# A change to a kernel

A Trainium2 kernel in raw Bass. Each change is traced through the code before it is run; then its result is given, and at the end why.

## The inputs

From the reference program:

~~~python
D_MODEL = 1024
BATCH = 1
SEQ = 2048
DEPTH = 2
DEC_BATCH = 8
DEC_SEQ = 1
PAST_LEN = 2048
PAGE_SIZE = 128
D_MIX = D_MODEL
A_HEADS = 8
A_KV_HEADS = 2
A_HEAD_DIM = 64
A_GROUP = A_HEADS // A_KV_HEADS
A_WIDTH = A_HEADS * A_HEAD_DIM
KV_WIDTH = A_KV_HEADS * A_HEAD_DIM
WINDOW = 128
BLOCK = 128
ROPE_THETA = 10000.0
B_WIDTH = D_MIX // 4
B_HEAD_DIM = 64
B_HEADS = B_WIDTH // B_HEAD_DIM
DECAY_LORA = 32
AAA_LORA = 32
B_SHIFT = 3 * B_WIDTH + DECAY_LORA + AAA_LORA
LNX_EPS = 1e-5 * 8 ** 2
C_WIDTH = D_MIX - A_WIDTH - B_WIDTH
C_BLOCKS = 4
C_BLOCK_DIM = C_WIDTH // C_BLOCKS
CONV_W = 4
LRU_C = 8.0
EPS = 1e-6
IN_SIZES = (A_WIDTH, KV_WIDTH, KV_WIDTH, A_WIDTH, B_SHIFT, B_WIDTH, C_WIDTH, C_WIDTH)
P_IN = sum(IN_SIZES)
IN_OFFSETS = tuple(int(o) for o in np.cumsum(IN_SIZES)[:-1])
B_OFFSETS = (B_WIDTH, 2 * B_WIDTH, 3 * B_WIDTH, 3 * B_WIDTH + DECAY_LORA)
kernel_name = "hymba_swa_rwkv7_rglru_step"
~~~

The reference program's inputs, by name, type and shape:

~~~text
x_prompt: float32 [1, 2048, 1024]
x_sample: float32 [8, 1, 1024]
c_prompt: float32 [1, 1024]
c_sample: float32 [8, 1024]
cache_swa_k: float32 [2, 8, 128, 2, 64]
cache_swa_v: float32 [2, 8, 128, 2, 64]
state_rwkv_shift: float32 [2, 8, 832]
state_rwkv_wkv: float32 [2, 8, 4, 64, 64]
state_lru_conv: float32 [2, 8, 3, 256]
state_lru_h: float32 [2, 8, 256]
norm_pre: float32 [2, 1024]
norm_post: float32 [2, 1024]
w_mod: float32 [2, 1024, 3072]
b_mod: float32 [2, 3072]
w_in: float32 [2, 1024, 2880]
w_out: float32 [2, 1024, 1024]
attn_sinks: float32 [2, 8]
rwkv_mu: float32 [2, 832]
rwkv_w0: float32 [2, 256]
rwkv_w_up: float32 [2, 32, 256]
rwkv_a0: float32 [2, 256]
rwkv_a_up: float32 [2, 32, 256]
rwkv_k_k: float32 [2, 256]
rwkv_k_a: float32 [2, 256]
rwkv_r_k: float32 [2, 4, 64]
rwkv_lnx_w: float32 [2, 256]
rwkv_lnx_b: float32 [2, 256]
lru_conv_w: float32 [2, 4, 256]
lru_conv_b: float32 [2, 256]
lru_gate_a_w: float32 [2, 4, 64, 64]
lru_gate_a_b: float32 [2, 256]
lru_gate_x_w: float32 [2, 4, 64, 64]
lru_gate_x_b: float32 [2, 256]
lru_lambda: float32 [2, 256]
~~~

## The kernel

This version passes the check below. Parts that the changes do not touch are left out, as marked.

~~~python
from contextlib import ExitStack
import numpy as np
import concourse.bass as bass
from concourse import mybir
ALU = mybir.AluOpType
ACT = mybir.ActivationFunctionType
F32 = mybir.dt.float32
BF16 = mybir.dt.bfloat16
AX_X = mybir.AxisListType.X
P = 128
D = 1024
KC = D // P
SEQ = 2048
NT = SEQ // P
DEPTH = 2
B = 8
HD = 64
HALF = HD // 2
HEADS = 8
KV = 2
CH = 64
NCH = P // CH
PAIRS = 2
U = PAIRS * NCH
LORA = 32
SHIFT = 832
PAST = 2048
SCALE = HD ** -0.5
EPS = 1e-6
LNX_EPS = 64e-5
LRU_C = 8.0
DECAY = float(np.exp(-0.5))
NEG = -1e30
PIN = 2880
C_R, C_K, C_V, C_WA, C_KA, C_Q, C_XC, C_VA, C_GB, C_GC, C_GA = (
    0, 256, 512, 768, 832, 960, 1472, 1728, 1856, 2112, 2368)
PRM = {}
# ... lines 38 to 41 left out
NPRM = sum(n for _, n in PRM.values())
CST = {}
for _name, _n in (("ident", 128), ("ones", 128), ("mst", 128), ("ms", 128), ("mit", 128), ("reset", 256)):
    CST[_name] = (sum(n for _, n in CST.values()), _n)
NCST = sum(n for _, n in CST.values())
DCST = {}
for _name, _n in (("perm", 128), ("stack", 64), ("rowb", 8), ("cos", 1), ("sin", 1)):
    DCST[_name] = (sum(n for _, n in DCST.values()), _n)
NDCST = sum(n for _, n in DCST.values())
def DONE(n):
    return n + 2
def BEFORE(n):
    return n + 1
def STEP(n, k, per):
    return n * per + (per + k)
class Link:
    def __init__(self, eng, sem, per):
        self.eng, self.sem, self.per, self.k, self.base = eng, sem, per, 0, 0
    def start(self, n):
        self.k, self.base = 0, n * self.per
    def __call__(self, ins):
        self.k += 1
        ins.then_inc(self.sem, 1)
        self.eng.wait_ge(self.sem, self.base + self.k)
    def end(self):
        assert self.k == self.per, (self.sem, self.k, self.per)
def over(ap, axis, count):
    v = ap.unsqueeze(axis)
    shape = list(v.shape)
    shape[axis] = count
    return v.to_broadcast(shape)
TILE_SEMS = """x_squared rms_root xn_ready xT_lo xT_hi hT_lo hT_hi
# ... lines 74 to 76 left out
 xv_mm xv_out xcT_mm xcb_ready conv_ready lru_mm gates_ready lru_exps lru_t lru_root h_ready yC_ready
 gbc_mm gbc_out gbcT_mm gates_T ga_mm ga_out
 rope_ready qT_mm kT_mm qT_ready kT_ready qbd
 s0_mm s1_mm neg0 neg1 es0 es1 exp0 exp1 pT0_mm pT1_mm pT0_act pT0_dve pT1_act pT1_dve pv_mm yA_tm yAT_mm yA_ready window_moved
 u_out y_mm y_sq y_root yn_ready ynT_mm yB_ready ytm_ready
 s_mm o0_mm o1_mm o_squared o_root o_ready""".split()
TILE_STEPS = {"inv_mm": 5, "inv_act": 5, "inv_dve": 4, "q_mm5": 5, "q_dve": 4, "rh_ready": 2, "rh_mm": 2, "u_mm": 2,
              "u_act": 2, "s_ready": 2}
ACT_SEMS = """rms_root hT_lo x_squared rk_out vwk_out pB_ready q_out xv_out tw_ready sgw_ready a_ready xcb_ready kknorm
 exps_ready gbc_out inv_act bt_out gates_T gates_ready lru_exps qT_ready kT_ready lru_root ga_out es0 es1 exp0 exp1
 u_act pT0_act pT1_act y_sq y_root yA_ready o_squared o_root""".split()
PE_SEMS = [k for k in TILE_SEMS + list(TILE_STEPS) if k.endswith("_mm") or k in ("xT_lo", "xT_hi", "q_mm5")]
DVE_SEMS = [k for k in TILE_SEMS + list(TILE_STEPS) if k not in PE_SEMS and k not in ACT_SEMS]
PE_STEPS = """ssq_mm proj_mm perm_mm lora_mm kk_mm lru_mm bonus_mm sa_mm vb_mm sr_mm s_mm mean_mm var_mm pt_mm pv_mm o_mm
 ossq_mm""".split()
ACT_STEPS = """root silu tw sig w kknorm gates lru_exps lru_root exp yroot oroot""".split()
DVE_STEPS = """sq ms h proj xs u kksq bonus_in skk vdiag bonus qrows s_new sr y neg ysq lru_t var pd h_new pt ys osq oms""".split()
SAMPLE_SEMS = ("pe", "act", "dve", "x_s", "in_small", "kv_in", "stored")
def AT(step, l):
    steps = next(x for x in (PE_STEPS, ACT_STEPS, DVE_STEPS) if step in x)
    return l * len(steps) + steps.index(step) + 1
DCHUNKS = [(128 * j, 128) for j in range(6)] + [(C_WA, 64), (C_KA, 128)] + [(C_Q + 128 * j, 128) for j in range(4)] + \
    [(C_XC, 128), (C_XC + 128, 128), (C_VA, 128), (C_GB, 128), (C_GB + 128, 128), (C_GC, 128), (C_GC + 128, 128)] + \
    [(C_GA + 128 * j, 128) for j in range(4)]
DGROUPS = ((C_R, 512, (0, 1, 2, 3)), (C_V, 448, (4, 5, 6, 7)), (C_Q, 512, (8, 9, 10, 11)), (C_XC, 384, (12, 13, 14)),
           (C_GB, 512, (15, 16, 17, 18)), (C_GA, 512, (19, 20, 21, 22)))
MODG = 3 * D // 512
ROWS = MODG + len(DGROUPS) + 2
DVE_X = 5
DVE_T, DVE_L, DVE_D, YVAR, OVAR = 38, 13, 49, 29, 36
def program(nc, d):
    with ExitStack() as ctx:
        def sb(name, shape, dt=F32):
            return ctx.enter_context(nc.sbuf_tensor(name, shape, dt))
        def sem(name):
            return ctx.enter_context(nc.semaphore(name))
# ... lines 113 to 138 left out
        RA = sb("RA", [P, 2048])
        RB = sb("RB", [P, 1024])
        small = sb("small", [P, 64])
        tw = sb("tw", [2 * LORA, P])
        W1 = sb("W1", [P, 4, 256])
# ... lines 144 to 150 left out
        G = sb("G", [P, 3, 512])
        Q = sb("Q", [P, U, CH])
        RH = sb("RH", [P, PAIRS, HD])
        Ub = sb("Ub", [P, PAIRS, HD])
        S = sb("S", [P, 2, PAIRS, HD])
# ... lines 156 to 159 left out
        xsT = sb("xsT", [P, KC, B])
        sgw, cum, cx, Em = (W1[:, k, :] for k in range(4))
        Ex = cx
        Nbd = W1[:, 0:2, :].rearrange("p a (b c) -> p (a b) c", c=P)
        NTbd = W1[:, 2:4, :].rearrange("p a (b c) -> p (a b) c", c=P)
        Qbd = NTbd
        av, kkv, kmod, tmp = (W2[:, k, :] for k in range(4))
        btk = W2[:, 0:2, :].rearrange("p a (b c) -> p (a b) c", c=P)
        ktk = W2[:, 2:4, :].rearrange("p a (b c) -> p (a b) c", c=P)
        ytm = W2[:, 0, :].rearrange("p (u v) -> p u v", v=HD)
        qT = stA[:, :].rearrange("p (c t) -> p c t", c=4)
        G2T, G3T, G4T = (G[:, k, :].rearrange("p (u c) -> p u c", c=P) for k in range(3))
        xr = G[:, 0:2, :].rearrange("p a b -> p (a b)")
# ... lines 173 to 177 left out
        PT = RB[:, :].rearrange("p (f s q) -> p f s q", f=2, q=P)
        rot = RB[:, 0:640]
        s = {k: sem("s_" + k) for k in TILE_SEMS + list(TILE_STEPS)}
        smp = {k: sem("d_" + k) for k in SAMPLE_SEMS}
        L = {k: sem("l_" + k) for k in (
            "const", "prm", "win", "wout", "wmod0", "wmod1", "wmod2", "mod_mm", "modT_mm", "row_mm", "row_out", "silu_c", "mod_out", "gpc", "gp_mm",
            "gp_out", "sp1", "sp2", "sp3", "cleared", "cast", "state", "x_in", "rope_in", "xr_in", "y_out",
            "dve_t", "dve_x", "act_t", "dve_l", "act_l", "zeros", "layer_end", "dve_d")}
        at = [0]
        def view(n, *shape):
            v = RA[:, at[0]:at[0] + n]
            at[0] += n
            if len(shape) == 2:
                v = v.rearrange("p (a b) -> p a b", b=shape[1])
            elif len(shape) == 3:
                v = v.rearrange("p (a b c) -> p a b c", b=shape[1], c=shape[2])
            return v
# ... lines 195 to 221 left out
        def dcon(name):
            o, n = DCST[name]
            return dcst[:, o:o + n]
        wmod = [v.rearrange("p (k c) -> p k c", c=P) for v in (RA[:, 0:1024], RA[:, 1024:2048], RB[:, :])]
        wmod_in = [L["wmod0"], L["wmod1"], L["wmod2"]]
        def par(name, rows=P):
            o, n = PRM[name]
            return prm[0:rows, o:o + n]
        def con(name):
            o, n = CST[name]
            return cst[:, o:o + n]
# ... lines 233 to 235 left out
        PS = {k: ctx.enter_context(nc.psum_tensor(k, [P, 512], F32))
              for k in ("G0", "G1", "M0", "M1", "M2", "M3", "M4", "M5")}
        G0, G1, M0, M1, M2, M3, M4, M5 = PS["G0"], PS["G1"], PS["M0"], PS["M1"], PS["M2"], PS["M3"], PS["M4"], PS["M5"]
# ... lines 239 to 241 left out
            sp.sem_inc(L["y_out"], 16)
            sp.sem_inc(L["state"], 16)
# ... lines 244 to 250 left out
                def rows(x, i):
                    return x[bass.ds(i * P, P), :]
                def load(i, n):
                    sp.dma_start(xa[:, :], rows(src, i)).then_inc(L["x_in"], 16)
                    sp.wait_ge(s["rope_ready"], BEFORE(n))
                    sp.dma_start(rope[:, :], d["rope"][i]).then_inc(L["rope_in"], 16)
                def residual_and_store(i, n):
                    sp.wait_ge(s["y_mm"], DONE(n))
                    sp.dma_start(xr, rows(src, i)).then_inc(L["xr_in"], 16)
                    sp.wait_ge(s["o_ready"], DONE(n))
                    sp.dma_start(rows(dst, i), ob).then_inc(L["y_out"], 16)
# ... lines 262 to 305 left out
        def _(pe):
# ... lines 307 to 309 left out
            def T(out, in_, rows=P):
                return nc.tensor.transpose(out, in_, ident[0:rows, 0:rows])
            def fill(out, col, width, ks):
                for k in ks:
                    last = mm(out[:, 0:width], hT[:, k, :], Win[:, k, col:col + width], start=k == 0, stop=k == KC - 1)
                return last
            with pe.Fori(0, DEPTH) as l:
                def to_channels(group, row, out, rows, chunks):
                    pe.wait_ge(L["row_out"], l * ROWS + (row + 1))
                    for start, width, column in chunks:
                        last = mm(out[0:width, column:column + rows], rowbuf[group % 2][0:rows, start:start + width],
                                  ident[0:rows, 0:rows], start=True, stop=True)
                    return last
                def mod_channels(g):
                    return to_channels(g, g, M0, 1 + B, [(P * j, P, 9 * (4 * g + j)) for j in range(4)])
# ... lines 325 to 344 left out
                def x_lo(m):
                    pe.wait_ge(s["xn_ready"], DONE(m))
                    pe.wait_ge(s["gbc_out"], BEFORE(m))
                    for k in range(4):
                        last = T(G0[:, P * k:P * k + P], xn[:, P * k:P * k + P])
                    last.then_inc(s["xT_lo"], 1)
                def x_hi(m):
                    pe.wait_ge(s["pT0_act"], BEFORE(m))
                    for k in range(4, 8):
                        last = T(M3[:, P * (k - 4):P * (k - 4) + P], xn[:, P * k:P * k + P])
                    last.then_inc(s["xT_hi"], 1)
                def fill_rk(m):
                    pe.wait_ge(s["hT_lo"], DONE(m))
                    pe.wait_ge(s["hT_hi"], DONE(m))
                    fill(G0, C_R, 512, range(KC)).then_inc(s["rk_mm"], 1)
                def fill_vwk(m):
                    pe.wait_ge(s["yA_tm"], BEFORE(m))
                    fill(G1, C_V, 448, range(KC)).then_inc(s["vwk_mm"], 1)
                def channels_rk(m):
                    pe.wait_ge(s["rk_out"], DONE(m))
                    pe.wait_ge(s["ytm_ready"], BEFORE(m))
                    for k in range(4):
                        last = T(M2[:, P * k:P * k + P], stA[:, P * k:P * k + P])
                    last.then_inc(s["rkT_mm"], 1)
                def channels_vw(m):
                    pe.wait_ge(s["vwk_out"], DONE(m))
                    pe.wait_ge(s["yB_ready"], BEFORE(m))
                    T(M3[:, 0:P], stB[:, 0:P])
                    T(M3[:, P:2 * P], stB[:, P:2 * P])
                    T(M3[0:64, 2 * P:3 * P], stB[:, 256:320]).then_inc(s["vwT_mm"], 1)
                def tile(n, ahead):
                    pe.wait_ge(s["xs_ready"], DONE(n))
                    pe.wait_ge(s["pT1_dve"], BEFORE(n))
                    T(M1[:, 0:P], xs[:, 4, :])
                    T(M1[:, P:2 * P], xs[:, 5, :]).then_inc(s["vbT_mm"], 1)
                    pe.wait_ge(s["tw_ready"], DONE(n))
                    pe.wait_ge(s["pT1_act"], BEFORE(n))
# ... lines 382 to 385 left out
                    pe.wait_ge(s["pB_ready"], DONE(n))
                    mm(M2[:, 0:256], ones, tmp, start=True, stop=True).then_inc(s["kksum_mm"], 1)
                    fill(G0, C_Q, 512, range(KC)).then_inc(s["q_mm"], 1)
                    fill(G1, C_XC, 384, range(KC)).then_inc(s["xv_mm"], 1)
                    pe.wait_ge(s["q_out"], DONE(n))
                    fill(G0, C_GB, 512, range(KC)).then_inc(s["gbc_mm"], 1)
                    pe.wait_ge(s["xv_out"], DONE(n))
                    pe.wait_ge(s["o_ready"], BEFORE(n))
# ... lines 394 to 396 left out
                    pe.wait_ge(s["kknorm"], DONE(n))
                    mm(M2[:, 256:512], ones, bonv[:, :], start=True, stop=True).then_inc(s["bonus_mm"], 1)
                    pe.wait_ge(s["bd_ready"], DONE(n))
                    pe.wait_ge(s["a_ready"], DONE(n))
                    pe.wait_ge(s["vst_ready"], DONE(n))
                    pe.wait_ge(s["s_ready"], STEP(n, 0, 2))
                    def gram(out, a, b):
                        for u in range(U):
                            last = mm(out[:, P * u:P * u + P], a[:, u, :], b[:, u, :], start=True, stop=True)
                        return last
                    gram(M0, bti, kap).then_inc(s["g1T_mm"], 1)
                    gram(M1, kap, bti).then_inc(s["g1_mm"], 1)
                    gram(M3, kti, kap).then_inc(s["g2T_mm"], 1)
                    pe.wait_ge(s["xcb_ready"], DONE(n))
                    gram(M4, bti, rti).then_inc(s["g3T_mm"], 1)
                    gram(M5, kti, rti).then_inc(s["g4T_mm"], 1)
                    pe.wait_ge(s["ntn_ready"], DONE(n))
                    def squares(level):
                        for u in range(U):
                            last = mm(M0[:, P * u:P * u + P], NTbd[:, u, :], Nbd[:, u, :], start=True, stop=True)
                        if level < 5:
                            for u in range(U):
                                last = mm(M1[:, P * u:P * u + P], Nbd[:, u, :], NTbd[:, u, :], start=True, stop=True)
                        last.then_inc(s["inv_mm"], 1)
                    def multiply(level):
                        pe.wait_ge(s["inv_act"], STEP(n, level, 5))
                        if level > 1:
                            pe.wait_ge(s["q_dve"], STEP(n, level - 1, 4))
                        for u in range(U):
                            last = mm(M2[:, CH * u:CH * u + CH], Nbd[:, u, :], Q[:, u, :], start=True, stop=True)
                        last.then_inc(s["q_mm5"], 1)
                    squares(1)
                    pe.wait_ge(s["g_ready"], DONE(n))
                    for u in range(U):
                        T(M3[:, P * u:P * u + P], bti[:, u, :])
                    for u in range(U):
                        last = T(M4[:, P * u:P * u + P], kti[:, u, :])
                    last.then_inc(s["btT_mm"], 1)
                    fill(G1, C_GA, 512, range(0, 2))
                    pe.wait_ge(s["bonus_out"], DONE(n))
                    multiply(1)
                    pe.wait_ge(s["inv_dve"], STEP(n, 1, 4))
                    squares(2)
                    pe.wait_ge(s["conv_ready"], DONE(n))
                    pe.wait_ge(s["bt_out"], DONE(n))
                    for k in range(4):
                        last = mm(M3[:, P * k:P * k + P], gatew[:, k, :], lu[:, k % 2, :], start=True, stop=True)
                    last.then_inc(s["lru_mm"], 1)
                    pe.wait_ge(s["gbc_out"], DONE(n))
                    for k in range(4):
                        last = T(M4[:, P * k:P * k + P], stA[:, P * k:P * k + P])
                    last.then_inc(s["gbcT_mm"], 1)
                    fill(G1, C_GA, 512, range(2, 4))
                    multiply(2)
                    pe.wait_ge(s["inv_dve"], STEP(n, 2, 4))
                    squares(3)
                    fill(G1, C_GA, 512, range(4, 6))
                    pe.wait_ge(s["rope_ready"], DONE(n))
                    pe.wait_ge(s["gates_ready"], DONE(n))
                    for k in range(4):
                        last = T(M3[:, P * k:P * k + P], qk[:, P * k:P * k + P])
                    last.then_inc(s["qT_mm"], 1)
                    pe.wait_ge(s["gates_T"], DONE(n))
                    T(M4[:, 0:P], qk[:, 512:640]).then_inc(s["kT_mm"], 1)
                    multiply(3)
                    pe.wait_ge(s["inv_dve"], STEP(n, 3, 4))
                    squares(4)
                    fill(G1, C_GA, 512, range(6, 8)).then_inc(s["ga_mm"], 1)
                    def scores(j, ma, mb):
                        for g, m in ((0, ma), (1, mb)):
                            mm(m[:, :].rearrange("p (c k) -> p c k", c=2), identb[:, :], over(mk[:, :], 1, 2),
                               start=True, stop=False, skip_group_check=True)
                            for c in range(2):
                                last = mm(m[:, 256 * c:256 * c + 256], qT[HD * g:HD * g + HD, 2 * j + c, :],
                                          kT[HD * g:HD * g + HD, :], start=False, stop=True, skip_group_check=True)
                        return last
                    multiply(4)
                    pe.wait_ge(s["inv_dve"], STEP(n, 4, 4))
                    squares(5)
                    pe.wait_ge(s["qT_ready"], DONE(n))
                    pe.wait_ge(s["kT_ready"], DONE(n))
                    scores(0, M3, M4).then_inc(s["s0_mm"], 1)
                    multiply(5)
                    def probs(j, ma, mb):
                        for f, m in ((0, ma), (1, mb)):
                            for k in range(4):
                                last = T(m[:, P * k:P * k + P], Pm[:, j, k, P * f:P * f + P])
                        return last
                    def values(j):
                        for k in range(4):
                            g = k % 2
                            for f in range(2):
                                last = mm(G1[:, HD * (4 * j + k):HD * (4 * j + k) + HD], PT[:, f, k, :],
                                          Vt[:, f, HD * g:HD * g + HD], start=f == 0, stop=f == 1)
                        return last
                    def right_side(m):
                        prev = S[:, m % 2]
                        for p in range(PAIRS):
                            u = NCH * p + m
                            mm(M5[:, HD * p:HD * p + HD], kap[:, u, :], prev[:, p, :], start=True, stop=False)
                            last = mm(M5[:, HD * p:HD * p + HD], G2T[:, u, :], Vst[:, u, :], start=False, stop=True)
                        last.then_inc(s["rh_mm"], 1)
                    def solve(m):
                        pe.wait_ge(s["rh_ready"], STEP(n, m + 1, 2))
                        for p in range(PAIRS):
                            u = NCH * p + m
                            last = mm(M5[:, P + HD * p:P + HD * p + HD], Qbd[:, u, :], RH[:, p, :], start=True, stop=True)
                        last.then_inc(s["u_mm"], 1)
                    def next_state(m):
                        prev = S[:, m % 2]
                        pe.wait_ge(s["u_act"], STEP(n, m + 1, 2))
                        for p in range(PAIRS):
                            u = NCH * p + m
                            o = M5[:, 256 + HD * p:256 + HD * p + HD]
                            mm(o, ident, prev[:, p, :], start=True, stop=False)
                            mm(o, btk[:, u, :], Ub[:, p, :], start=False, stop=False)
                            last = mm(o, ktk[:, u, :], Vst[:, u, :], start=False, stop=True)
                        return last
                    def outputs(m):
                        prev = S[:, m % 2]
                        for p in range(PAIRS):
                            u = NCH * p + m
                            o = M2[:, HD * u:HD * u + HD]
                            mm(o, rti[:, u, :], prev[:, p, :], start=True, stop=False)
                            mm(o, G3T[:, u, :], Ub[:, p, :], start=False, stop=False)
                            last = mm(o, G4T[:, u, :], Vst[:, u, :], start=False, stop=True)
                        return last
                    pe.wait_ge(L["zeros"], l + 1)
                    right_side(0)
                    scores(1, M0, M1).then_inc(s["s1_mm"], 1)
                    pe.wait_ge(s["qbd"], DONE(n))
                    solve(0)
# ... lines 529 to 532 left out
                    if ahead:
                        x_lo(n + 1)
                    pe.wait_ge(s["s_ready"], STEP(n, 1, 2))
                    right_side(1)
                    pe.wait_ge(s["pT0_act"], DONE(n))
# ... lines 538 to 567 left out
                    def project(h, o):
                        for k in range(KC):
                            last = mm(o[:, :], yT[:, k, :], Wout[:, k, 512 * h:512 * h + 512], start=k == 0,
                                      stop=k == KC - 1)
                        return last
# ... lines 573 to 594 left out
                def proj_channels(g):
                    first, _, chunks = DGROUPS[g]
                    return to_channels(g, MODG + g, M1, B, [(DCHUNKS[j][0] - first, DCHUNKS[j][1], B * j) for j in chunks])
# ... lines 598 to 664 left out
        def _(act):
            for name in ACT_SEMS:
                act.sem_inc(s[name], TILE_STEPS.get(name, 1))
            A = nc.scalar.activation
# ... lines 669 to 674 left out
            with act.Fori(0, DEPTH) as l:
# ... lines 676 to 694 left out
                def x_square(m):
                    act.wait_ge(L["x_in"], (m + 1) * 16)
                    act.wait_ge(s["rope_ready"], BEFORE(m))
                    A(RB[:, :], xa[:, :], ACT.Square, accum_out=small[:, 0:1]).then_inc(s["x_squared"], 1)
                def x_root(m):
                    act.wait_ge(L["dve_x"], m * DVE_X + 1)
                    A(small[:, 2:3], small[:, 1:2], ACT.Sqrt).then_inc(s["rms_root"], 1)
                def h_lo(m):
                    act.wait_ge(s["xT_lo"], DONE(m))
                    for k in range(4):
                        last = A(hT[:, k, :], G0[:, P * k:P * k + P], ACT.Identity, bias=mod[:, k, 0:1],
                                 scale=gs[:, k, 0:1])
                    last.then_inc(s["hT_lo"], 1)
                def copy_rk(m):
                    act.wait_ge(s["rk_mm"], DONE(m))
                    act.wait_ge(s["yAT_mm"], BEFORE(m))
                    A(stA[:, :], G0[:, :], ACT.Copy).then_inc(s["rk_out"], 1)
                def copy_vwk(m):
                    act.wait_ge(s["vwk_mm"], DONE(m))
                    act.wait_ge(s["yA_tm"], BEFORE(m))
                    A(stB[:, 0:320], G1[:, 0:320], ACT.Copy)
                    A(qk[:, 512:640], G1[:, 320:448], ACT.Copy).then_inc(s["vwk_out"], 1)
                def channels_rk(m):
                    act.wait_ge(s["rkT_mm"], DONE(m))
                    act.wait_ge(s["carried"], BEFORE(m))
                    A(pB[:, 0:4, 1:P + 1], M2[:, :].rearrange("p (c t) -> p c t", c=4), ACT.Copy)
                def channels_vw(m):
                    act.wait_ge(s["vwT_mm"], DONE(m))
                    A(pB[:, 4:6, 1:P + 1], M3[:, 0:256].rearrange("p (c t) -> p c t", c=2), ACT.Copy)
                    A(pB[0:64, 6, 1:P + 1], M3[0:64, 256:384], ACT.Copy).then_inc(s["pB_ready"], 1)
                def low_rank(m):
                    act.wait_ge(s["xs_ready"], DONE(m))
                    A(tw[0:32, :], xs[0:32, 6, :], ACT.Tanh)
                    A(tw[32:64, :], xs[32:64, 6, :], ACT.Copy).then_inc(s["tw_ready"], 1)
                def tile(n, ahead):
                    act.wait_ge(s["lora_mm"], DONE(n))
# ... lines 731 to 738 left out
                    act.wait_ge(s["kksum_mm"], DONE(n))
                    A(kkv, M2[:, 0:256], ACT.Sqrt).then_inc(s["kknorm"], 1)
                    act.wait_ge(s["cum_ready"], DONE(n))
                    A(Em, cum, ACT.Exp, scale=DECAY)
                    A(Ep[:, :], cum, ACT.Exp, scale=-DECAY)
                    A(Ex, cx, ACT.Exp, scale=-DECAY).then_inc(s["exps_ready"], 1)
                    act.wait_ge(s["q_mm"], DONE(n))
                    A(qk[:, 0:512], G0[:, :], ACT.Copy).then_inc(s["q_out"], 1)
                    act.wait_ge(s["xv_mm"], DONE(n))
                    act.wait_ge(s["window_moved"], BEFORE(n))
                    A(stA[:, 0:256], G1[:, 0:256], ACT.Copy)
                    A(Vt[:, 1, :], G1[:, 256:384], ACT.Copy).then_inc(s["xv_out"], 1)
                    act.wait_ge(s["xcT_mm"], DONE(n))
                    act.wait_ge(s["conv_ready"], BEFORE(n))
                    A(xcb[:, :, 3:P + 3], M4[:, 0:256].rearrange("p (c t) -> p c t", c=2), ACT.Copy)\
                        .then_inc(s["xcb_ready"], 1)
                    act.wait_ge(s["gbc_mm"], DONE(n))
                    A(stA[:, :], G0[:, :], ACT.Silu).then_inc(s["gbc_out"], 1)
                    def power(level):
                        act.wait_ge(s["inv_mm"], STEP(n, level, 5))
                        if level > 1:
                            act.wait_ge(s["q_mm5"], STEP(n, level - 1, 5))
                        A(Nbd, M0[:, :].rearrange("p (u c) -> p u c", c=P), ACT.Copy).then_inc(s["inv_act"], 1)
                    power(1)
                    act.wait_ge(s["btT_mm"], DONE(n))
                    A(btk, M3[:, :].rearrange("p (u c) -> p u c", c=P), ACT.Copy)
                    A(ktk, M4[:, :].rearrange("p (u c) -> p u c", c=P), ACT.Copy).then_inc(s["bt_out"], 1)
                    power(2)
                    act.wait_ge(s["gbcT_mm"], DONE(n))
                    act.wait_ge(s["o1_mm"], BEFORE(n))
                    A(yT[:, 4:8, :], M4[:, :].rearrange("p (c t) -> p c t", c=4), ACT.Copy).then_inc(s["gates_T"], 1)
                    act.wait_ge(s["lru_mm"], DONE(n))
                    for c in range(2):
# ... lines 772 to 774 left out
                    act.wait_ge(s["gates_ready"], DONE(n))
                    act.wait_ge(L["y_out"], n * 16 + 16)
                    power(3)
                    for c in range(2):
# ... lines 779 to 784 left out
                    act.wait_ge(s["qT_mm"], DONE(n))
                    A(qT[:, :, :], M3[:, :].rearrange("p (c t) -> p c t", c=4), ACT.Copy).then_inc(s["qT_ready"], 1)
                    act.wait_ge(s["kT_mm"], DONE(n))
                    A(kT[:, P:2 * P], M4[:, 0:P], ACT.Copy).then_inc(s["kT_ready"], 1)
                    power(4)
                    if ahead:
# ... lines 791 to 798 left out
                    def exps(j, ma, mb, neg, es, done):
                        act.wait_ge(neg, DONE(n))
                        if j == 0:
                            act.wait_ge(s["yC_ready"], DONE(n))
                        A(small[:, 40 + 4 * j:44 + 4 * j], small[:, 32 + 4 * j:36 + 4 * j], ACT.Exp).then_inc(es, 1)
                        for k in range(4):
                            m = mb if k % 2 else ma
                            last = A(Pm[:, j, k, :], m[:, 256 * (k // 2):256 * (k // 2) + 256], ACT.Exp,
                                     bias=small[:, 16 + 4 * j + k:17 + 4 * j + k], scale=SCALE,
                                     accum_out=small[:, 24 + 4 * j + k:25 + 4 * j + k])
                        last.then_inc(done, 1)
                    exps(0, M3, M4, s["neg0"], s["es0"], s["exp0"])
                    act.wait_ge(s["u_mm"], STEP(n, 1, 2))
                    A(Ub[:, :, :], M5[:, P:2 * P].rearrange("p (a b) -> p a b", a=2), ACT.Copy).then_inc(s["u_act"], 1)
                    act.wait_ge(s["pT0_mm"], DONE(n))
                    A(PT[:, 0, :, :], M3[:, :].rearrange("p (k q) -> p k q", k=4), ACT.Copy).then_inc(s["pT0_act"], 1)
                    exps(1, M0, M1, s["neg1"], s["es1"], s["exp1"])
                    if ahead:
                        h_lo(n + 1)
                    act.wait_ge(s["u_mm"], STEP(n, 2, 2))
                    A(Ub[:, :, :], M5[:, P:2 * P].rearrange("p (a b) -> p a b", a=2), ACT.Copy).then_inc(s["u_act"], 1)
                    act.wait_ge(s["pT1_mm"], DONE(n))
                    A(PT[:, 0, :, :], M0[:, :].rearrange("p (k q) -> p k q", k=4), ACT.Copy).then_inc(s["pT1_act"], 1)
                    act.wait_ge(s["ytm_ready"], DONE(n))
                    A(Q[:, :, :], ytm[:, :, :], ACT.Square).then_inc(s["y_sq"], 1)
# ... lines 824 to 882 left out
        def _(dve):
# ... lines 884 to 899 left out
            with dve.Fori(0, DEPTH) as l:
# ... lines 901 to 943 left out
                def x_mean(m):
                    front.start(m)
                    dve.wait_ge(s["x_squared"], DONE(m))
                    front(ts(small[:, 1:2], small[:, 0:1], 1.0 / D, EPS, ALU.mult, ALU.add))
                def x_norm(m):
                    dve.wait_ge(s["rms_root"], DONE(m))
                    front(rcp(small[:, 7:8], small[:, 2:3]))
                    ts(xn, xa[:, :], small[:, 7:8], None, ALU.mult).then_inc(s["xn_ready"], 1)
                def h_hi(m):
                    dve.wait_ge(s["xT_hi"], DONE(m))
                    for k in range(4, 8):
                        last = ts(hT[:, k, :], M3[:, P * (k - 4):P * (k - 4) + P], gs[:, k, 0:1], mod[:, k, 0:1],
                                  ALU.mult, ALU.add)
                    last.then_inc(s["hT_hi"], 1)
# ... lines 958 to 960 left out
                def token_shift(m):
# ... lines 962 to 968 left out
                    dve.wait_ge(s["xs_ready"], DONE(m))
                    cp(pB[:, :, 0:1], pB[:, :, P:P + 1]).then_inc(s["carried"], 1)
                    dve.wait_ge(s["y_mm"], BEFORE(m))
                    front(tt(kkr.rearrange("p (c t) -> p c t", c=2), xs[:, 2:4, :], over(par("kk"), 2, P), ALU.mult))
                    tt(tmp, kkr, kkr, ALU.mult).then_inc(s["sq_ready"], 1)
                    front.end()
                def tile(n, ahead):
# ... lines 976 to 1008 left out
                    dve.wait_ge(s["vwk_out"], DONE(n))
                    dve.wait_ge(L["rope_in"], (n + 1) * 16)
                    q4 = qk[:, :].rearrange("p (h a f) -> p h a f", a=2, f=HALF)
                    r4 = rot.rearrange("p (h a f) -> p h a f", a=2, f=HALF)
# ... lines 1013 to 1021 left out
                    dve.wait_ge(s["g1_mm"], DONE(n))
                    stt(Nbd, u3(M1), -1.0, over(con("ms"), 1, U), ALU.mult, ALU.mult).then_inc(s["ntn_ready"], 1)
                    dve.wait_ge(s["ntn_ready"], DONE(n))
                    for h in range(2):
                        r = slice(HD * h, HD * h + HD)
                        last = tt(Q[r, :, :], NTbd[r, :, r], over(ident[r, r], 1, U), ALU.add)
                    link(last)
                    dve.wait_ge(s["o_ready"], BEFORE(n))
                    dve.wait_ge(s["g2T_mm"], DONE(n))
                    tt(G2T, u3(M3), over(con("mst"), 1, U), ALU.mult)
                    dve.wait_ge(s["g3T_mm"], DONE(n))
                    tt(G3T, u3(M4), over(con("mit"), 1, U), ALU.mult)
                    dve.wait_ge(s["g4T_mm"], DONE(n))
                    tt(G4T, u3(M5), over(con("mit"), 1, U), ALU.mult).then_inc(s["g_ready"], 1)
                    dve.wait_ge(s["bonus_mm"], DONE(n))
                    tt(bonv[:, :], M2[:, 256:512], xsv, ALU.mult).then_inc(s["bonus_out"], 1)
                    def power_T(level):
                        dve.wait_ge(s["inv_mm"], STEP(n, level, 5))
                        cp(NTbd, u3(M1)).then_inc(s["inv_dve"], 1)
                    def product(level):
                        dve.wait_ge(s["q_mm5"], STEP(n, level, 5))
                        tt(Q[:, :, :], Q[:, :, :], M2[:, 0:256].rearrange("p (u c) -> p u c", c=CH), ALU.add)\
                            .then_inc(s["q_dve"], 1)
                    power_T(1)
                    dve.wait_ge(s["xcb_ready"], DONE(n))
                    cw, cb = par("cw"), par("cb")
                    for c in range(2):
                        last = ts(lu[:, c, :], xcb[:, c, 0:P], cw[:, c:c + 1], cb[:, c:c + 1], ALU.mult, ALU.add)
                    link(last)
                    for t in range(1, 4):
# ... lines 1052 to 1054 left out
                        link(last)
                    cp(xcb[:, :, 0:3], xcb[:, :, P:P + 3]).then_inc(s["conv_ready"], 1)
                    product(1)
                    power_T(2)
# ... lines 1059 to 1061 left out
                    stt(lth, la2, 1.0, lth, ALU.add, ALU.mult).then_inc(s["lru_t"], 1)
                    product(3)
                    power_T(4)
                    product(4)
                    if ahead:
                        x_mean(n + 1)
                    dve.wait_ge(s["lru_root"], DONE(n))
                    ts(lth[:, :, 0:1], lth[:, :, 0:1], flag[:, 0:1], None, ALU.max)
                    link(tt(la2, lgi, lu, ALU.mult))
                    tt(la2, la2, lth, ALU.mult)
                    link(ms(flag[:, :], 0.0))
                    for c in range(2):
                        last = nc.vector.tensor_tensor_scan(lh[:, c, :], laa[:, c, :], la2[:, c, :], hcar[:, c:c + 1],
# ... lines 1075 to 1079 left out
                    def maxima(j, ma, mb, ready, neg):
                        dve.wait_ge(ready, DONE(n))
                        mx = small[:, 8 + 4 * j:12 + 4 * j].rearrange("p (c g) -> p c g", g=2)
                        for g, m in ((0, ma), (1, mb)):
                            last = red(mx[:, :, g], m[:, :].rearrange("p (c k) -> p c k", c=2), AX_X, ALU.max)
                        link(last)
                        m4, sk = small[:, 8 + 4 * j:12 + 4 * j], par("sink")[:, 4 * j:4 * j + 4]
                        link(stt(m4, m4, SCALE, sk, ALU.mult, ALU.max))
                        ts(small[:, 16 + 4 * j:20 + 4 * j], m4, -1.0, None, ALU.mult)
                        tt(small[:, 32 + 4 * j:36 + 4 * j], sk, m4, ALU.subtract).then_inc(neg, 1)
                    dve.wait_ge(s["inv_mm"], STEP(n, 5, 5))
                    link(ms(Qbd, 0.0))
                    maxima(0, M3, M4, s["s0_mm"], s["neg0"])
                    dve.wait_ge(s["q_mm5"], STEP(n, 5, 5))
                    for h in range(2):
                        r = slice(HD * h, HD * h + HD)
                        last = tt(Qbd[r, :, r], Q[r, :, :], M2[r, 0:256].rearrange("p (u c) -> p u c", c=CH), ALU.add)
                    last.then_inc(s["qbd"], 1)
                    def rhs(m):
                        dve.wait_ge(s["rh_mm"], STEP(n, m + 1, 2))
                        ts(RH[:, :, :], M5[:, 0:P].rearrange("p (a b) -> p a b", a=2), -1.0, None, ALU.mult)\
                            .then_inc(s["rh_ready"], 1)
                    def state(m, ready, value):
                        dve.wait_ge(ready, value)
                        pend = Ep[:, :].rearrange("p (a t) -> p a t", a=2)[:, :, CH * m + CH - 1:CH * m + CH]
                        tt(S[:, (m + 1) % 2, :, :], M5[:, 256:384].rearrange("p (a b) -> p a b", a=2),
                           pend.to_broadcast([P, 2, HD]), ALU.mult).then_inc(s["s_ready"], 1)
                    rhs(0)
                    maxima(1, M0, M1, s["s1_mm"], s["neg1"])
                    dve.wait_ge(s["pT0_mm"], DONE(n))
                    cp(PT[:, 1, :, :], M4[:, :].rearrange("p (k q) -> p k q", k=4)).then_inc(s["pT0_dve"], 1)
                    if ahead:
                        x_norm(n + 1)
                    state(0, s["s_mm"], DONE(n))
                    rhs(1)
                    dve.wait_ge(s["pT1_mm"], DONE(n))
                    cp(PT[:, 1, :, :], M1[:, :].rearrange("p (k q) -> p k q", k=4)).then_inc(s["pT1_dve"], 1)
                    if ahead:
                        h_hi(n + 1)
# ... lines 1119 to 1140 left out
                    cp(Vt[:, 0, :], Vt[:, 1, :])
                    cp(mk[:, 0:P], mkprev[:, 1, :]).then_inc(s["window_moved"], 1)
                    dve.wait_ge(s["ynT_mm"], DONE(n))
                    yb = Ep
# ... lines 1145 to 1175 left out
                def signal(ins, step):
                    ins.then_inc(smp["dve"], 1)
                    dve.wait_ge(smp["dve"], AT(step, l))
# ... lines 1179 to 1311 left out
def _lay_out(inp):
    f = np.float32
    g = {k: np.ascontiguousarray(np.asarray(v)) for k, v in inp.items()}
    def channels(x, n):
        return x.reshape(DEPTH, n, P).transpose(0, 2, 1)
    def heads(x, axis):
        sh = list(x.shape)
        x = x.reshape(sh[:axis] + [KV, 4, HD] + sh[axis + 1:])
        x = np.moveaxis(x, axis, axis + 1)
        return x.reshape(sh)
# ... lines 1322 to 1333 left out
    dsink = np.concatenate([np.tile(sinks, (1, B)), np.zeros((DEPTH, 64), f)], axis=1)[:, :, None]
# ... lines 1335 to 1364 left out
    reset = np.tile((np.arange(256) % CH != 0).astype(f), (P, 1))
# ... lines 1366 to 1379 left out
    a["dcst"] = np.concatenate([perm, np.tile(np.eye(HD, dtype=f), (2, 1)), rowb, cos[PAST, i % HALF][:, None],
                                (sin[PAST, i % HALF] * sign)[:, None]], axis=1)
    return {k: np.ascontiguousarray(v, dtype=f) for k, v in a.items()}
_OUTS = {
# ... lines 1384 to 1387 left out
def kernel(**inputs):
# ... lines 1389 to 1392 left out
    d = {k: nc.dram_tensor("in_" + k, v.shape, F32, kind="ExternalInput").ap() for k, v in arrays.items()}
    d.update({k: nc.dram_tensor("out_" + k, v, F32, kind="ExternalOutput").ap() for k, v in _OUTS.items()})
    d["x_mid"] = nc.dram_tensor("x_mid", (SEQ, D), F32, kind="Internal").ap()
# ... lines 1396 to 1416 left out
~~~

## The check

Each version is built for the chip and then run in the instruction-level simulator with its race detector on. The run must end, and the outputs must be finite and agree with the reference within bounds. A version can fail by a data race, a semaphore race, a deadlock, NaN or inf, wrong values, a read of memory that it has not written, or a refusal by the build. The simulator fills memory that was never written with NaN and refuses most reads of bytes that still belong to an earlier tile.

## Change 1, to the kernel above

~~~diff
--- before.py
+++ after.py
@@ -80,7 +80,7 @@
  s0_mm s1_mm neg0 neg1 es0 es1 exp0 exp1 pT0_mm pT1_mm pT0_act pT0_dve pT1_act pT1_dve pv_mm yA_tm yAT_mm yA_ready window_moved
  u_out y_mm y_sq y_root yn_ready ynT_mm yB_ready ytm_ready
  s_mm o0_mm o1_mm o_squared o_root o_ready""".split()
-TILE_STEPS = {"inv_mm": 5, "inv_act": 5, "inv_dve": 4, "q_mm5": 5, "q_dve": 4, "rh_ready": 2, "rh_mm": 2, "u_mm": 2,
+TILE_STEPS = {"inv_mm": 5, "inv_act": 5, "inv_dve": 5, "q_mm5": 5, "q_dve": 4, "rh_ready": 2, "rh_mm": 2, "u_mm": 2,
               "u_act": 2, "s_ready": 2}
 ACT_SEMS = """rms_root hT_lo x_squared rk_out vwk_out pB_ready q_out xv_out tw_ready sgw_ready a_ready xcb_ready kknorm
  exps_ready gbc_out inv_act bt_out gates_T gates_ready lru_exps qT_ready kT_ready lru_root ga_out es0 es1 exp0 exp1
@@ -163,6 +163,8 @@
         Nbd = W1[:, 0:2, :].rearrange("p a (b c) -> p (a b) c", c=P)
         NTbd = W1[:, 2:4, :].rearrange("p a (b c) -> p (a b) c", c=P)
         Qbd = NTbd
+        Nh = [W1[HD * h:HD * h + HD, :, :].rearrange("p a b -> p (a b)").rearrange("p (w u c) -> p w u c", w=2, c=P)
+              [:, :, :, HD * h:HD * h + HD] for h in range(2)]
         av, kkv, kmod, tmp = (W2[:, k, :] for k in range(4))
         btk = W2[:, 0:2, :].rearrange("p a (b c) -> p (a b) c", c=P)
         ktk = W2[:, 2:4, :].rearrange("p a (b c) -> p (a b) c", c=P)
@@ -412,18 +414,21 @@
                     gram(M5, kti, rti).then_inc(s["g4T_mm"], 1)
                     pe.wait_ge(s["ntn_ready"], DONE(n))
                     def squares(level):
-                        for u in range(U):
-                            last = mm(M0[:, P * u:P * u + P], NTbd[:, u, :], Nbd[:, u, :], start=True, stop=True)
-                        if level < 5:
+                        for w in range(2 if level < 5 else 1):
                             for u in range(U):
-                                last = mm(M1[:, P * u:P * u + P], Nbd[:, u, :], NTbd[:, u, :], start=True, stop=True)
+                                for h, m in ((0, M0), (1, M1)):
+                                    last = mm(m[HD * h:HD * h + HD, 256 * w + CH * u:256 * w + CH * u + CH],
+                                              Nh[h][:, 1 - w, u, :], Nh[h][:, w, u, :], start=True, stop=True)
                         last.then_inc(s["inv_mm"], 1)
                     def multiply(level):
                         pe.wait_ge(s["inv_act"], STEP(n, level, 5))
+                        pe.wait_ge(s["inv_dve"], STEP(n, level, 5))
                         if level > 1:
                             pe.wait_ge(s["q_dve"], STEP(n, level - 1, 4))
                         for u in range(U):
-                            last = mm(M2[:, CH * u:CH * u + CH], Nbd[:, u, :], Q[:, u, :], start=True, stop=True)
+                            for h, m in ((0, M2), (1, G0)):
+                                r = slice(HD * h, HD * h + HD)
+                                last = mm(m[r, CH * u:CH * u + CH], Nh[h][:, 0, u, :], Q[r, u, :], start=True, stop=True)
                         last.then_inc(s["q_mm5"], 1)
                     squares(1)
                     pe.wait_ge(s["g_ready"], DONE(n))
@@ -435,7 +440,6 @@
                     fill(G1, C_GA, 512, range(0, 2))
                     pe.wait_ge(s["bonus_out"], DONE(n))
                     multiply(1)
-                    pe.wait_ge(s["inv_dve"], STEP(n, 1, 4))
                     squares(2)
                     pe.wait_ge(s["conv_ready"], DONE(n))
                     pe.wait_ge(s["bt_out"], DONE(n))
@@ -448,7 +452,6 @@
                     last.then_inc(s["gbcT_mm"], 1)
                     fill(G1, C_GA, 512, range(2, 4))
                     multiply(2)
-                    pe.wait_ge(s["inv_dve"], STEP(n, 2, 4))
                     squares(3)
                     fill(G1, C_GA, 512, range(4, 6))
                     pe.wait_ge(s["rope_ready"], DONE(n))
@@ -459,7 +462,6 @@
                     pe.wait_ge(s["gates_T"], DONE(n))
                     T(M4[:, 0:P], qk[:, 512:640]).then_inc(s["kT_mm"], 1)
                     multiply(3)
-                    pe.wait_ge(s["inv_dve"], STEP(n, 3, 4))
                     squares(4)
                     fill(G1, C_GA, 512, range(6, 8)).then_inc(s["ga_mm"], 1)
                     def scores(j, ma, mb):
@@ -471,7 +473,6 @@
                                           kT[HD * g:HD * g + HD, :], start=False, stop=True, skip_group_check=True)
                         return last
                     multiply(4)
-                    pe.wait_ge(s["inv_dve"], STEP(n, 4, 4))
                     squares(5)
                     pe.wait_ge(s["qT_ready"], DONE(n))
                     pe.wait_ge(s["kT_ready"], DONE(n))
@@ -758,7 +759,9 @@
                         act.wait_ge(s["inv_mm"], STEP(n, level, 5))
                         if level > 1:
                             act.wait_ge(s["q_mm5"], STEP(n, level - 1, 5))
-                        A(Nbd, M0[:, :].rearrange("p (u c) -> p u c", c=P), ACT.Copy).then_inc(s["inv_act"], 1)
+                        k = 2 if level < 5 else 1
+                        A(Nh[0][:, 0:k], M0[0:HD, 0:256 * k].rearrange("p (w u c) -> p w u c", w=k, c=CH), ACT.Copy)\
+                            .then_inc(s["inv_act"], 1)
                     power(1)
                     act.wait_ge(s["btT_mm"], DONE(n))
                     A(btk, M3[:, :].rearrange("p (u c) -> p u c", c=P), ACT.Copy)
@@ -1037,11 +1040,15 @@
                     tt(bonv[:, :], M2[:, 256:512], xsv, ALU.mult).then_inc(s["bonus_out"], 1)
                     def power_T(level):
                         dve.wait_ge(s["inv_mm"], STEP(n, level, 5))
-                        cp(NTbd, u3(M1)).then_inc(s["inv_dve"], 1)
+                        k = 2 if level < 5 else 1
+                        cp(Nh[1][:, 0:k], M1[HD:P, 0:256 * k].rearrange("p (w u c) -> p w u c", w=k, c=CH))\
+                            .then_inc(s["inv_dve"], 1)
                     def product(level):
                         dve.wait_ge(s["q_mm5"], STEP(n, level, 5))
-                        tt(Q[:, :, :], Q[:, :, :], M2[:, 0:256].rearrange("p (u c) -> p u c", c=CH), ALU.add)\
-                            .then_inc(s["q_dve"], 1)
+                        for h, m in ((0, M2), (1, G0)):
+                            r = slice(HD * h, HD * h + HD)
+                            last = tt(Q[r, :, :], Q[r, :, :], m[r, 0:256].rearrange("p (u c) -> p u c", c=CH), ALU.add)
+                        last.then_inc(s["q_dve"], 1)
                     power_T(1)
                     dve.wait_ge(s["xcb_ready"], DONE(n))
                     cw, cb = par("cw"), par("cb")
@@ -1065,6 +1072,7 @@
                     product(4)
                     if ahead:
                         x_mean(n + 1)
+                    power_T(5)
                     dve.wait_ge(s["lru_root"], DONE(n))
                     ts(lth[:, :, 0:1], lth[:, :, 0:1], flag[:, 0:1], None, ALU.max)
                     link(tt(la2, lgi, lu, ALU.mult))
@@ -1091,9 +1099,9 @@
                     link(ms(Qbd, 0.0))
                     maxima(0, M3, M4, s["s0_mm"], s["neg0"])
                     dve.wait_ge(s["q_mm5"], STEP(n, 5, 5))
-                    for h in range(2):
+                    for h, m in ((0, M2), (1, G0)):
                         r = slice(HD * h, HD * h + HD)
-                        last = tt(Qbd[r, :, r], Q[r, :, :], M2[r, 0:256].rearrange("p (u c) -> p u c", c=CH), ALU.add)
+                        last = tt(Qbd[r, :, r], Q[r, :, :], m[r, 0:256].rearrange("p (u c) -> p u c", c=CH), ALU.add)
                     last.then_inc(s["qbd"], 1)
                     def rhs(m):
                         dve.wait_ge(s["rh_mm"], STEP(n, m + 1, 2))
~~~

### Trace

1. Hunks in order.
- TILE_STEPS: `inv_dve` goes from 4 to 5 steps per tile.
- `Nh`: two views of W1, `[64, w, u, 64]`. `Nh[h][:, 0]` is Nbd rows 64h..64h+63 with columns 64h..64h+63 of each u. `Nh[h][:, 1]` is the same block of NTbd.
- `squares`: 64-row products. h=0 goes to M0 rows 0-63, h=1 to M1 rows 64-127, with N² in columns 0-255 and the transposed square in 256-511.
- `multiply`: h=0 to M2 rows 0-63, h=1 to G0 rows 64-127, with an added `inv_dve` wait. Four separate `inv_dve` waits are removed.
- `power` (ACT): copies M0 rows 0-63 to `Nh[0][:, 0:k]`.
- `power_T` (DVE): copies M1 rows 64-127 to `Nh[1][:, 0:k]`.
- `product` and the Qbd sum read M2 and G0. `power_T(5)` is added after `x_mean`.

2. Values and shapes. W1 per partition is 4*256 = 1024 elements. Split as w=2, u=4, c=128, w=0 is elements 0-511 (Nbd) and w=1 is 512-1023 (NTbd). For w=0, `Nh[h][:, 1]` is stationary and `Nh[h][:, 0]` moving: (Nᵀ)ᵀN = N². For w=1, (N)ᵀNᵀ = (Nᵀ)². Columns reach 256+64*3+64 = 512, exactly one bank. In `multiply`, the stationary block and `Q[r, u, :]` both start at 64h. Only diagonal blocks are used, and the Qbd clear covers NTbd later. The arithmetic agrees.

3. Do the two row tiles collide in PSUM? The Trainium skill's PSUM page warns that different row tiles must not write one bank and quadrant together. Here h=0 writes M0 or M2 and h=1 writes M1 or G0. Operand starts 0 and 64 and output starts 0 and 64 are legal tile positions. Each group has `start=True`, so stale bits do not matter. DVE takes only one PSUM input in each `tt`.

4. Semaphore counts. DVE preloads `inv_dve`, presumably through the same table (its initial block is left out; the ACT one uses `TILE_STEPS.get(name, 1)`). For n=0, STEP(0,1,5)=6 and STEP(0,5,5)=10; for n=1 level 1 it is 11; for n=15 level 5 it is 85. Five increments per tile are needed: levels 1, 2, 4 and 5 are printed, and level 3 lies in omitted lines 1059 to 1061, which are unchanged.

5. Can `power_T(5)` close a cycle? It needs `squares(5)`, issued after `multiply(4)`, which needs `inv_act` and `inv_dve` level 4 and `q_dve` level 3. DVE has issued all of its share before `power_T(5)`. `multiply(5)` then needs `inv_dve` level 5, which waits for nothing behind `multiply(5)`. No cycle appears.

6. M0 and M1 reuse. `squares(2)` overwrites what `power(1)` and `power_T(1)` read. `multiply(1)` stands before it and waits for both `inv_act` 6 and `inv_dve` 6, so the removed waits are replaced. A middle trip, level 3, waits for 8 and 8. `scores(1, M0, M1)` follows `multiply(5)`, which waits for 10 and 10.

7. G0 is new in this stretch. `multiply(1)` writes it after `fill(G0, C_GB...)`. ACT reads that fill in the Silu with `gbc_out`, ahead of `power(1)` in a strict FIFO, and `multiply(1)` waits for `inv_act`. The next `multiply` waits `q_dve` for the DVE read. `x_lo(n + 1)` follows `pe.wait_ge(s["qbd"], DONE(n))`, and `qbd` is attached to the last G0 reader. G0 is ordered.

8. The NTbd rows have a new writer. Before, only DVE wrote NTbd during the powers. Now `A(Nh[0][:, 0:k], ...)` with k=2 at level 1 has ACT write NTbd rows 0-63, columns 0-63 of each u. Who reads those bytes? PE in `squares(1)`, finished by `inv_mm`. DVE also reads them, in `last = tt(Q[r, :, :], NTbd[r, :, r], over(ident[r, r], 1, U), ALU.add)` with h=0: exactly the same elements.

9. Is that DVE read ordered before `power(1)` on ACT? The read is issued after `ntn_ready` has been incremented. PE passes `pe.wait_ge(s["ntn_ready"], DONE(n))`, runs `squares(1)` and increments `inv_mm`. ACT waits only for `act.wait_ge(s["inv_mm"], STEP(n, level, 5))` at level 1, since the `q_mm5` wait needs level > 1. The first wait on any DVE product after the Q sum is PE's `g_ready`, and it comes after `squares(1)`. The `link(last)` wait is DVE's own. On ACT, the lines just before are `gbc_mm`, Silu and `power(1)`, with no DVE wait for Q. So for n=0 `inv_mm` can reach 6 and ACT may write while the Q read is unfinished. The Trainium skill's overview says engines run in parallel and synchronise only through semaphores, so nothing orders this pair.

10. Did the earlier form have this pair? Its ACT copy wrote Nbd only, which the Q sum does not read, and NTbd was overwritten by DVE itself behind `link(last)`. The fault is created by the change, and recurs on every tile. In time, the DVE read starts early against sixteen small matmuls, so values would probably still be right; the missing order remains.

11. Other W1 pairs. DVE's `power_T(1)` writes rows 64-127 after its own Q read. `power_T(2)` overwrites `Nh[1][:, 0]` read by `multiply(1)`; `inv_mm` level 2 comes behind that multiply on PE, where MATMULs complete in order. ACT's level 5 copy has k=1 and avoids NTbd, so `ms(Qbd, 0.0)` does not meet it; its level 4 write lies behind `inv_act` 4, before `squares(5)`. These are ordered.

12. Forecast: the unordered pair of step 9, the DVE read of NTbd rows 0-63 against the ACT write by `power(1)`, should be reported in the first tile as a data race. No build refusal, deadlock or wrong formula was found ahead of it. The remaining doubt is whether the detector judges by ordering or by overlap in time.

Verdict before the run: it fails with a data race (chance of passing: 10 in 100).

### Result

The version failed with a data race.

~~~text
RaceCondition: Single-core race (core 0)
WRITE(W1) without proper synchronization with prior op READ(W1) which is DVE instruction #85, but this WRITE is only synchronized with DVE instructions through #84.
Prior Instruction I-2684 : DVE TensorTensor wait:S[s_ntn_ready]>=R[DVE_tmp_2605] out=[dt.float32@Q_set:[[256, 64], [1, 256]]] in=[dt.float32@W1_set+512:[[1024, 64], [128, 4], [1, 64]], dt.float32@cst_set:[[896, 64], [0, 4], [1, 64]]] op=AluOpType.add 
Current Instruction I-2054 : ACT Activation wait:S[s_inv_mm]>=R[Activation_tmp_2051] out=[dt.float32@W1_set:[[1024, 64], [128, 8], [1, 64]]] in=[dt.float32@M0_set:[[512, 64], [1, 512]], 0, 1, 0] func=ActivationFunctionType.Copy  update:S[s_inv_act]++1
~~~

## Trying a fix

Step 9 found this fault. The prior READ(W1), I-2684, is its h=0 Q sum, DVE #85; the WRITE, I-2054, is the level 1 copy, whose s_inv_mm wait reaches DVE only through #84. The repair must order power(1) after that sum; g_ready is incremented behind link(last), so it does.

~~~diff
--- before.py
+++ after.py
@@ -763,4 +763,5 @@
                         A(Nh[0][:, 0:k], M0[0:HD, 0:256 * k].rearrange("p (w u c) -> p w u c", w=k, c=CH), ACT.Copy)\
                             .then_inc(s["inv_act"], 1)
+                    act.wait_ge(s["g_ready"], DONE(n))
                     power(1)
                     act.wait_ge(s["btT_mm"], DONE(n))
~~~

DVE waits in link(last) for the Q sum before it forms G2T, and g_ready follows G4T, so ACT now writes NTbd after the read. The three masks need grams issued before squares(1) and no inv_act, and btT_mm already depends on g_ready, so no cycle arises. No count changes. Later levels are ordered through inv_mm. The remaining risk is a fault in W1 or G0 that this one hid, possibly through left-out lines. Chance of passing: 86 in 100.

The patched version passed the check.

The run confirms that the W1 race is gone and that no second fault showed in the simulator; the patched version was not run on a chip. The wait cures the fault but adds more order than needed: ACT's level 1 copy can no longer overlap the masks G2T, G3T and G4T. The whole change stays. That `link` waits for the sum is read from the printed `Link` class; the line that makes `link` is left out.

## Why change 1 failed

The deciding rule is that engines are ordered only through semaphores, as step 9 takes from the Trainium skill's overview. A signal attached to one DVE instruction says nothing of the next one. Before the change, DVE itself overwrote NTbd, behind `link(last)`, and ACT's copy left NTbd alone. A chip has the same missing order. An early ACT write would corrupt Q, though the timing margin was not run.

The trace in hindsight. The forecast was right. Step 9 decided it and step 8 named the same elements; both hold. Recounted: STEP(0,1,5)=6, STEP(0,5,5)=10, STEP(15,5,5)=85, and `squares(1)` issues 2*4*2=16 matmuls. The result settles step 12's doubt: the detector judged by ordering, not by overlap in time. Step 4 rested on left-out lines for the preload and for level 3, and step 5's claim about DVE's share rested partly on the same lines. The patched version's pass agrees with both.

To carry over. When a copy on one engine is widened to bytes that it did not write before, look for every earlier read and write of those bytes on other engines and check that the new writer's wait descends from that access's completion, not from a signal issued just before it.
